# A change to a kernel

A Trainium2 kernel in raw Bass. Each change is traced through the code before it is run; then its result is given, and at the end why.

## The inputs

From the reference program:

~~~python
D_MODEL = 1024
BATCH = 1
SEQ = 256
DEPTH = 2
DEC_BATCH = 1
DEC_SEQ = 64
PAST_LEN = 128
CHUNK = 64
Q_BLOCK = 128
HEAD_DIM = 64
MIX_WIDTH = D_MODEL
H_MEM = 4
MEM_WIDTH = H_MEM * HEAD_DIM
SELF_WIDTH = MIX_WIDTH - MEM_WIDTH
H_A = SELF_WIDTH // (2 * HEAD_DIM)
H_B = SELF_WIDTH // HEAD_DIM
N_MEM = 256
N_BUCKETS = 32
REL_MAX_DIST = 128
D_FF = ((8 * D_MODEL // 3 + 127) // 128) * 128
N_A = DEPTH // 2
N_B = DEPTH - N_A
EPS = 1e-6
NEG_INF = -1e30
SCALE = HEAD_DIM ** -0.5
kernel_name = 'yoco_diff_fox_streaming_step'
~~~

The reference program's inputs, by name, type and shape:

~~~text
x_prompt: float32 [1, 256, 1024]
x_sample: float32 [1, 64, 1024]
mem_prompt: float32 [1, 256, 1024]
cache_a_k: float32 [1, 1, 128, 6, 2, 64]
cache_a_v: float32 [1, 1, 128, 6, 128]
cache_b_k: float32 [1, 128, 12, 64]
cache_b_v: float32 [1, 128, 12, 64]
cache_b_logf: float32 [1, 128, 12]
cache_mem_k: float32 [2, 1, 256, 4, 64]
cache_mem_v: float32 [2, 1, 256, 4, 64]
rel_table: float32 [32, 6]
g_ffn1: float32 [2, 1024]
w_ffn1_in: float32 [2, 1024, 5632]
w_ffn1_out: float32 [2, 2816, 1024]
g_attn: float32 [2, 1024]
g_ffn2: float32 [2, 1024]
w_ffn2_in: float32 [2, 1024, 5632]
w_ffn2_out: float32 [2, 2816, 1024]
w_out: float32 [2, 1024, 1024]
g_mem: float32 [2, 1024]
w_mkv: float32 [2, 1024, 512]
g_qm: float32 [2, 64]
g_km: float32 [2, 64]
w_in_a: float32 [1, 1024, 2560]
g_qa: float32 [1, 64]
g_ka: float32 [1, 64]
lam_q1: float32 [1, 64]
lam_k1: float32 [1, 64]
lam_q2: float32 [1, 64]
lam_k2: float32 [1, 64]
g_sub: float32 [1, 128]
w_in_b: float32 [1, 1024, 1024]
g_qb: float32 [1, 64]
g_kv: float32 [1024]
w_kv: float32 [1024, 1548]
b_f: float32 [12]
g_kb: float32 [64]
~~~

## The kernel

This version passes the check below. Parts that the changes do not touch are left out, as marked.

~~~python
import math
from contextlib import ExitStack
import concourse.bass as bass
import numpy as np
from concourse import mybir
F32 = mybir.dt.float32
F32R = mybir.dt.float32r
ALU = mybir.AluOpType
ACT = mybir.ActivationFunctionType
AX = mybir.AxisListType
P = 128
D = 1024
KD = D // P
D_FF = 2816
KF = D_FF // P
ROWS_P, ROWS_S, PAST, N_MEM = 256, 64, 128, 256
R = ROWS_P + ROWS_S
HD = 64
H_A, H_B, H_MEM = 6, 12, 4
N_BUCKETS = 32
EPS = 1e-6
SCALE = HD ** -0.5
NEG = -1e30
# ... lines 24 to 37 left out
PAIR0, TILE0, XN0 = {}, {}, {}
_n = _t = _x = 0
for _name, _pairs, _tiles, _xs in STAGES:
    PAIR0[_name], TILE0[_name], XN0[_name] = _n, _t, _x
    _n, _t, _x = _n + _pairs, _t + _tiles, _x + _xs
NEXT = {a[0]: b[0] for a, b in zip(STAGES, STAGES[1:])}
KIND = {"mkv": BLK, "in": BLK, "out": BLK_OUT, "pa": BLK, "pb": BLK, "wo": BLK, "kv": BLK}
# ... lines 45 to 63 stand in the diff
    at, table = 0, {}
    for name, n in sizes:
        table[name] = (at, n)
        at += n
    return table, at
EARLY_AT, EARLY = offsets([("gain", NGAIN), ("ones_d", 1), ("eps", 1), ("ident", P)])
SELECT_AT, SELECT = offsets([("selq", 14 + P), ("selo", 15 + P), ("spread", 8 * P)])
LATE_AT, LATE = offsets([("causal", 256), ("zero", 1), ("bf", H_B), ("clf", H_B)])
CHUNKED = [(0, 0, 0, 0, 64), (1, 0, 64, 128, 128), (2, 0, 192, 256, 192), (3, 1, 0, 512, 256), (4, 1, 256, 768, 192)]
# ... lines 73 to 79 stand in the diff
    units.append(dict(kind="mem_s", tile=6, q=[6, 7], segs=[(4, 0, 0, 0, 256), (4, 1, 0, 512, 256)],
                      turn=[(0, 0, 0), (128, 1, 0), (512, 0, 128), (640, 1, 128)], turned=(256, 256)))
    for t in (6, 7):
        units.append(dict(kind="mem", tile=t, q=[t] * 4,
                          segs=[(c, c // 2, 256 * (c % 2), 256 * c, 256) for c in range(4)],
                          turn=[(0, 0, 0), (128, 1, 0), (256, 0, 128), (384, 1, 128),
                                (512, 0, 256), (640, 1, 256), (768, 0, 384), (896, 1, 384)],
                          turned=(512, 512)))
    return units
STORED = {"in1": 16 * 6, "in2": 16 * 7}
UNITS = [attention_units(0), attention_units(1)]
NU = len(UNITS[0])
EW = 1024
DEC = 832
DEC_HI = 640
def encoder_kernel(nc, a):
    ctx = ExitStack()
    with ctx:
        def sb(name, shape, dt=F32, where=ctx):
            return where.enter_context(nc.sbuf_tensor(name, shape, dt))
        def sem(name):
            return ctx.enter_context(nc.semaphore(name))
        raw = [sb(f"raw{s}", [P, BLK]) for s in range(2)]
        whi = [sb(f"whi{s}", [P, BLK], F32R) for s in range(2)]
# ... lines 104 to 114 stand in the diff
            hlo = sb("hlo", [P, KF, R], F32R, region)
        with ExitStack() as region:
            wf_hi = sb("wf_hi", [P, WF], F32R, region)
            wf_lo = sb("wf_lo", [P, WF], F32R, region)
# ... lines 119 to 123 left out
        mixhi = sb("mixhi", [P, KD, R], F32R)
        mixlo = sb("mixlo", [P, KD, R], F32R)
# ... lines 126 to 132 left out
        with ExitStack() as region:
# ... lines 134 to 141 left out
            up = sb("up", [P, 2, R], F32, region)
            hid = sb("hid", [P, 2, R], F32, region)
            lz = sb("lz", [P, 3, H_B], F32, region)
            lt = sb("lt", [P, 6, 3, H_B], F32, region)
# ... lines 146 to 153 stand in the diff
            bias8 = sb("bias8", [P, H_A, 256], F32, region)
        kbT = sb("kbT", [P, 6, R])
        vrow = sb("vrow", [P, 3, 768])
        ckT = sb("ckT", [P, 6, PAST])
        cv = sb("cv", [P, 768])
# ... lines 159 to 161 left out
        cmv = sb("cmv", [P, 2, N_MEM])
        ssum = sb("ssum", [P, R])
        r = sb("r", [P, R])
        rs = sb("rs", [64, R], F32R)
        early = sb("early", [P, EARLY])
        select = sb("select", [P, SELECT], F32R)
# ... lines 168 to 174 stand in the diff
        lf = sb("lf", [P, 3, H_B])
        lf8 = sb("lf8", [P, 4, H_B])
        lf8_hi = sb("lf8_hi", [P, 3 * H_B + P], F32R)
# ... lines 178 to 180 left out
        banks = [ctx.enter_context(nc.psum_tensor(f"bank{i}", [P, 512], F32)) for i in range(6)]
        aux = [banks[4], banks[5]]
        OB = ctx.enter_context(nc.psum_tensor("outs", [P, 1024], F32))
        MS, HS = OB[:, 0:512], OB[:, 512:1024]
# ... lines 185 to 187 left out
        ident, gain, ones_d, epsc = (part(early, EARLY_AT, n) for n in ("ident", "gain", "ones_d", "eps"))
        selq, selo, spread = (part(select, SELECT_AT, n) for n in ("selq", "selo", "spread"))
        causal, zero, bfb, clf = (part(late, LATE_AT, n) for n in ("causal", "zero", "bf", "clf"))
        def out_tile_of(t):
            return qk[:, t if t < 6 else t + 6, :]
        def pair_of(column):
            return spread[:, column * P:(column + 1) * P]
# ... lines 195 to 198 left out
        acc_ready = sem("acc_ready")
# ... lines 200 to 207 left out
        hsq_ready = sem("hsq_ready")
        hsq_raw = sem("hsq_raw")
        hlo_ready = sem("hlo_ready")
        hstat = sem("hstat")
        hr_ready = sem("hr_ready")
        aux_ready = sem("aux_ready")
        aux_free = sem("aux_free")
# ... lines 215 to 217 left out
        hl_ready = sem("hl_ready")
        s_ready = sem("s_ready")
# ... lines 220 to 227 stand in the diff
        av_done = sem("av_done")
# ... lines 229 to 234 stand in the diff
        d_turns = sem("d_turns")
        dec_hi = sem("dec_hi")
# ... lines 237 to 269 left out
        def _(sp):
# ... lines 271 to 290 left out
            for q in range(4):
                sp.dma_start(raw[0][:, 512 * q:512 * (q + 1)], a["w_mkv"][0][:, 512 * q:512 * (q + 1)]
                             ).then_inc(d_piece[q] if q < 3 else landed[0], 16)
                sp.dma_start(memt[:, 2 * q:2 * q + 2], mem_v[:, 2 * q:2 * q + 2]).then_inc(d_mem[q], 16)
            sp.dma_start(raw[1][:], a["w_mkv"][1]).then_inc(landed[1], 16)
            load_stage("mkv1")
            sp.dma_start(x[:], a["xT"].rearrange("(k p) r -> p k r", p=P)).then_inc(d_x, 16)
            load_stage("in0")
            sp.dma_start(ckT[:], a["cakT"].rearrange("(k p) r -> p k r", p=P)).then_inc(d_cache_a, 16)
            sp.dma_start(cv[:], a["cav"]).then_inc(d_cache_a, 16)
            sp.dma_start(cmk[:], a["cmkT"][0].rearrange("(k p) r -> p k r", p=P)).then_inc(d_cache_a, 16)
            sp.dma_start(cmv[:], a["cmv"][0].rearrange("(k p) r -> p k r", p=P)).then_inc(d_cache_a, 16)
            for layer in range(2):
                st = f"mkv{layer}"
                sp.wait_ge(aux_free, AUX0[st] + 4)
                store(a["o_mkT"][layer].rearrange("(k p) r -> p k r", p=P), kmT[:, layer])
                store(a["o_mv"][layer].rearrange("(k p) r -> p k r", p=P), vm[:, layer])
# ... lines 308 to 314 stand in the diff
            sp.wait_ge(av_done, NU)
            sp.dma_start(ckT[:], a["cbkT"].rearrange("(k p) r -> p k r", p=P)).then_inc(d_cache_b, 16)
            sp.dma_start(cv[:], a["cbv"]).then_inc(d_cache_b, 16)
            sp.dma_start(cmk[:], a["cmkT"][1].rearrange("(k p) r -> p k r", p=P)).then_inc(d_cache_b, 16)
            sp.dma_start(cmv[:], a["cmv"][1].rearrange("(k p) r -> p k r", p=P)).then_inc(d_cache_b, 16)
            sp.dma_start(wf[:], a["wf"]).then_inc(d_cache_b, 16)
# ... lines 321 to 323 left out
            sp.wait_ge(acc_free, TILE0["kv"] + 12)
            store(a["o_bvT"].rearrange("(k p) r -> p k r", p=P), vT[:])
            load_stage("in2", 1)
            sp.wait_ge(aux_free, AUX0["dec"])
# ... lines 328 to 343 left out
        def _(pe):
            mm = nc.tensor.matmul
# ... lines 346 to 355 left out
            def row_norm(stage, w):
                g = NORM[stage]
                pe.wait_ge(ssum_step, KD * (g + 1))
                if g >= 1:
                    pe.wait_ge(r_ready, g)
                mm(MS[:, 0:w], ones_d[:].broadcast_to([P, P]), ssum[:, 0:w], start=True, stop=True).then_inc(ms_ready, 1)
            def wait_acc(t, depth=4):
                if not isinstance(t, int) or t >= depth:
                    pe.wait_ge(acc_free, t - depth + 1)
            def head_stat(hn, j, w):
# ... lines 366 to 374 stand in the diff
                mm(HS[:, 0:w], sel, s_lo[:, 0:w], start=False,
                   stop=j == s_n - 1).then_inc(hstat, 1)
            def wait_aux(f):
                if f >= 2:
                    pe.wait_ge(aux_free, f - 1)
            def head_broadcast(hn, f0, w, tiles=None):
                idx, s_n, _ = HNORM[hn]
# ... lines 382 to 392 stand in the diff
                for lo, n in chunks:
                    for v0 in range(0, tiles, 4):
# ... lines 395 to 401 left out
            def projection(stage, w, groups, tiles, xin=(xhi, xlo), norm_at=0, after=None):
                n0, t0, x0 = PAIR0[stage], TILE0[stage], XN0[stage]
# ... lines 404 to 424 left out
            def ffn_in(stage, stats=None, tail=None):
                n0, t0, x0 = PAIR0[stage], TILE0[stage], XN0[stage]
# ... lines 427 to 454 left out
            def ffn_out(stage):
                n0, t0 = PAIR0[stage], TILE0[stage]
# ... lines 457 to 475 left out
            def attention(layer, after_first=None):
                units, u0 = UNITS[layer], NU * layer
                def scores(i):
# ... lines 479 to 482 left out
                    last_of = {seg[1]: n for n, seg in enumerate(unit["segs"])}
                    for n, (c, b, at, _, keys) in enumerate(unit["segs"]):
                        first = n == 0 or unit["segs"][n - 1][1] != b
# ... lines 486 to 489 left out
                        fox = unit["kind"] == "fox"
# ... lines 491 to 498 left out
                        else:
# ... lines 500 to 502 left out
                            else:
                                mm(out[:, 0:PAST], stationary, ckT[:, t, :], start=not fox, stop=not fox)
                                last = mm(out[:, PAST:keys], stationary, k[:, ROWS_P:R], start=not fox, stop=True)
                        if last_of[b] == n:
# ... lines 507 to 522 stand in the diff
                    t, w = unit["tile"], pt[:, u % 2, :]
                    pe.wait_ge(pt_first, u + 1)
                    pe.wait_ge(pt_second, u + 1)
                    if u >= 1:
                        pe.wait_ge(o_taken, u)
                    own = slice(t * P, (t + 1) * P)
# ... lines 529 to 546 stand in the diff
                    after_first()
# ... lines 548 to 564 stand in the diff
                    elif layer == 0:
                        pe.wait_ge(sub_lo, k + 1)
                    else:
                        pe.wait_ge(mix_lo, 3 + k + 1)
                for j in range(8):
                    pair, slot, col = j // 4, (j // 2) % 2, j % 2
# ... lines 571 to 578 stand in the diff
                        wh, wl = whi[slot][:, w0:w0 + P], wlo[slot][:, w0:w0 + P]
                        mm(acc, wh, mixhi[:, k, :], start=n == 0, stop=False)
                        mm(acc, wh, mixlo[:, k, :], start=False, stop=False)
                        last = mm(acc, wl, mixhi[:, k, :], start=False, stop=n == 7)
                    last.then_inc(acc_ready, 1)
# ... lines 584 to 587 left out
            mm(banks[4][0:H_A, 0:NREL + 1], table[:], hot[:], start=True, stop=True).then_inc(trel_ready, 1)
# ... lines 589 to 598 left out
            def tail_mkv(layer, st):
                pe.wait_ge(bias_in, 1)
                pe.wait_ge(acc_free, TILE0[st] + 4)
# ... lines 602 to 606 left out
            def after_pa(j):
                if 10 <= j < 16:
                    head_broadcast("pa_q", AUX0["pa_q"], R, [j - 10])
            projection("pa", R, [("pa_q", 0, 2), ("pa_k", 6, 3)], 20, after=after_pa)
# ... lines 611 to 617 stand in the diff
            ffn_in("in1")
            ffn_out("out1")
            projection("kv", R, [("kv", 0, 2)], 12)
            wait_aux(AUX0["kv"])
# ... lines 622 to 644 left out
            def decays(j):
# ... lines 646 to 650 left out
                def add(out, chunk, at, w, first, last):
# ... lines 652 to 678 left out
        def _(act):
# ... lines 680 to 689 left out
            def inverse_root(src, np_, w, out_sem, n, tmp=(rt0, rt1, rt2)):
# ... lines 691 to 693 left out
                nc.scalar.activation(t2_, src, ACT.Ln, bias=epsc[0:np_, :]).then_inc(root, 1)
                act.wait_ge(root, roots[0] + 1)
                nc.scalar.activation(t0_, t2_, ACT.Exp, scale=-0.5).then_inc(root, 1)
                act.wait_ge(root, roots[0] + 2)
                nc.scalar.activation(t1_, t0_, ACT.Square).then_inc(root, 1)
                roots[0] += 3
                last_root[:] = [out_sem, n]
            def row_norm(stage, w):
                nc.scalar.preload_act_table_set("natural_log_exp_and_others")
                act.wait_ge(ms_ready, NORM[stage] + 1)
# ... lines 704 to 719 stand in the diff
            def stream_square(g, k, src, w):
                if g or k >= 2:
                    act.wait_ge(ssum_step, KD * g + k - 1)
                nc.scalar.activation(sq[:, k % 2, 0:w], src, ACT.Square).then_inc(sq_ready, 1)
            def projection(stage, w, groups, tiles, dst, roots_at, late_split=False, early_split=False,
                           after=None):
                n0, t0 = PAIR0[stage], TILE0[stage]
# ... lines 727 to 744 left out
            def ffn_in(stage, after_first=None, tail=None):
                n0, t0 = PAIR0[stage], TILE0[stage]
# ... lines 747 to 775 left out
            def ffn_out(stage, gname, xn):
                n0, t0 = PAIR0[stage], TILE0[stage]
# ... lines 778 to 797 left out
            def mix_out(stage, layer, gname, xn):
                n0, t0 = PAIR0[stage], TILE0[stage]
# ... lines 800 to 806 left out
            def attention(layer, after_first):
                units, u0 = UNITS[layer], NU * layer
                nc.scalar.preload_act_table_set("natural_log_exp_and_others")
                def exps(i, bank):
# ... lines 811 to 836 stand in the diff
                    else:
# ... lines 838 to 861 stand in the diff
            for q in range(4):
                act.wait_ge(d_piece[q] if q < 3 else landed[0], 16)
                nc.scalar.activation(whi[0][:, 512 * q:512 * (q + 1)], raw[0][:, 512 * q:512 * (q + 1)], ACT.Copy
# ... lines 865 to 928 left out
        def _(dve):
            tt, stt, ts = nc.vector.tensor_tensor, nc.vector.scalar_tensor_tensor, nc.vector.tensor_scalar
            chain = [0]
            def link(ins):
                ins.then_inc(dve_chain, 1)
                chain[0] += 1
                dve.wait_ge(dve_chain, chain[0])
            def f32(t):
                return t.bitcast(F32)
# ... lines 938 to 953 left out
            def head_root(hn, w, tmp=(rt0, rt1, rt2)):
                idx = HNORM[hn][0]
                if idx:
                    dve.wait_ge(aux_ready, HEAD_READ[hn])
                v, t0_ = newton(HS[0:64, 0:w], 64, w, tmp)
                val = tmp[1]
                link(tt(val[0:64, 0:w], v, t0_, ALU.mult))
                link(nc.vector.tensor_copy(rs[:, 0:w], val[0:64, 0:w]))
                tt(rs[32:64, 0:w], val[32:64, 0:w], f32(rs[32:64, 0:w]), ALU.subtract).then_inc(hr_ready, 1)
            def head_scale(hn, f0, dst, g, w, tiles=None):
                for j in range(HNORM[hn][1]) if tiles is None else tiles:
                    dve.wait_ge(aux_ready, f0 + j + 1)
                    stt(out=dst(j), in0=dst(j), scalar=g(j), in1=aux[(f0 + j) % 2][:, 0:w],
                        op0=ALU.mult, op1=ALU.mult).then_inc(aux_free, 1)
# ... lines 968 to 1010 left out
            def ffn_in(stage, after_first=None, tail=None):
                n0, t0 = PAIR0[stage], TILE0[stage]
# ... lines 1013 to 1042 left out
            def ffn_out(stage, gname, xn):
                n0, t0 = PAIR0[stage], TILE0[stage]
# ... lines 1045 to 1064 left out
            def mix_out(stage, layer, gname, xn):
                n0, t0 = PAIR0[stage], TILE0[stage]
                for j in range(8):
                    pair, slot, col = j // 4, (j // 2) % 2, j % 2
                    dve.wait_ge(acc_ready, t0 + j + 1)
                    tt(x[:, j, :], banks[(t0 + j) % 4][:, 0:R], x[:, j, :], ALU.add).then_inc(acc_free, 1)
                    dve.wait_ge(xn_hi, XN0[xn] + j + 1)
                    input_lo(x[:, j, :], GAIN[gname] + j, j, R)
                    if col == 1:
# ... lines 1074 to 1091 stand in the diff
                        elif unit["kind"] == "fox":
                            add = causal[:, low:low + keys]
# ... lines 1094 to 1149 stand in the diff
                            o = OB[half, 0:n * P].rearrange("p (c e r) -> p c e r", c=n, e=2)
# ... lines 1151 to 1173 stand in the diff
            for q in range(4):
                if q < 3:
                    dve.wait_ge(piece_hi, q + 1)
                else:
                    dve.wait_ge(hi_ready[0], 1)
                tt(wlo[0][:, 512 * q:512 * (q + 1)], raw[0][:, 512 * q:512 * (q + 1)],
                   f32(whi[0][:, 512 * q:512 * (q + 1)]), ALU.subtract).then_inc(piece_lo if q < 3 else lo_ready[0], 1)
                inputs_lo("mkv0", "mem0", lambda k: memt[:, k, :], N_MEM, tiles=(2 * q, 2 * q + 1))
# ... lines 1182 to 1293 left out
        def _(pool):
# ... lines 1295 to 1306 left out
            def head_squares_lo(hn, src, w, written, count, tiles=None):
                for j in range(HNORM[hn][1]) if tiles is None else tiles:
                    s = HNORM[hn][2] + j
                    pool.wait_ge(written, count(j))
                    if s >= 1:
                        pool.wait_ge(hlo_ready, s)
                    nc.gpsimd.tensor_tensor(hsq[:, 0:w], src(j), src(j), ALU.mult).then_inc(hsq_raw, 1)
                    pool.wait_ge(hsq_raw, s + 1)
                    if s >= 2:
                        pool.wait_ge(hstat, s - 1)
                    pool.wait_ge(hsq_ready, s + 1)
# ... lines 1318 to 1353 stand in the diff
                        nc.gpsimd.tensor_tensor(mixlo[:, 6:8, ROWS_P:R], qk[:, 12:14, ROWS_P:R],
                                                mixhi[:, 6:8, ROWS_P:R].bitcast(F32), ALU.subtract).then_inc(mix_lo, 1)
                    else:
# ... lines 1357 to 1366 stand in the diff
            head_squares_lo("mkv0", lambda j: kmT[:, 0, j, :], N_MEM, acc_free, lambda j: TILE0["mkv0"] + j + 1)
            pool.wait_ge(bias_in, 1)
            pool.dma_start(scratch.rearrange("p h x -> h p x"),
                           trel[:].unsqueeze(1).broadcast_to([H_A, 64, NREL + 1])).then_inc(d_scratch, 16)
# ... lines 1371 to 1373 left out
            row = H_A * (NREL + 1)
            shifted = bass.AP(scratch.tensor, 63, [[row - 1, 64], [NREL + 1, H_A], [1, 256]])
            for half in range(2):
# ... lines 1377 to 1386 stand in the diff
            head_squares_lo("kv", lambda j: kbT[:, j, :], R, acc_free, lambda j: TILE0["kv"] + j + 1)
            add_squares(5, R)
            pool.wait_ge(av_done, NU)
# ... lines 1390 to 1402 stand in the diff
           "o_lf": (R, H_B), "o_mkT": (2, 256, N_MEM), "o_mv": (2, N_MEM, 256)}
OUT_NAMES = list(OUTPUTS)
def _t5_bucket(rel):
    half = N_BUCKETS // 2
# ... lines 1407 to 1412 left out
def _constants():
# ... lines 1414 to 1416 left out
    sel = np.zeros((P, 14 + P), f)
    selo = np.zeros((P, 15 + P), f)
    def turn(first, middle, keys):
# ... lines 1420 to 1503 left out
~~~

## The check

Each version is built for the chip and then run in the instruction-level simulator with its race detector on. The run must end, and the outputs must be finite and agree with the reference within bounds. A version can fail by a data race, a semaphore race, a deadlock, NaN or inf, wrong values, a read of memory that it has not written, or a refusal by the build. The simulator fills memory that was never written with NaN and refuses most reads of bytes that still belong to an earlier tile. The race detector takes semaphore waits and drains, with what follows from them, as order. Queue order serves between TensorE's matmuls and transposes, except in the row-tile case below; on another engine it does not order a compute instruction's write after an earlier compute instruction's read, whatever the distance. It also counts as data races, when nothing orders them, two engines on one PSUM bank and 32-partition quadrant, reads included; two matmuls from different row tiles of one tiling mode into one bank and quadrant; and two Pool instructions in which different Q7 cores both read or both write the same 16 partitions, the cores being counted from each operand's start partition. A wait on an engine's compute instruction covers its earlier compute instructions. Most reads of SBUF or PSUM bytes last written under another tensor's name are refused, padding included.

## Change 1, to the kernel above

~~~diff
--- before.py
+++ after.py
@@ -45,19 +45,18 @@
 def block_size(stage):
     return KIND[stage.rstrip("0123456789")]
 NORM = {"mkv0": 0, "in0": 1, "pa": 2, "in1": 3, "kv": 4, "pb": 5, "in3": 6}
-HNORM = {"mkv0": (0, 2, 0), "mkv1": (1, 2, 2), "pa_q": (2, 6, 4), "pa_k": (3, 8, 10), "sub": (4, 6, 18),
-         "kv": (5, 6, 24), "pb_q": (6, 6, 30), "pb_m": (7, 2, 36)}
+HNORM = {"mkv0": (0, 2, 0), "mkv1": (1, 2, 2), "pa_q": (2, 6, 4), "pa_k": (3, 8, 10), "sub": (4, 6, None),
+         "kv": (5, 6, 18), "pb_q": (6, 6, 24), "pb_m": (7, 2, 30)}
 AUX0 = {"mkv0": 0}
 AUX0["mkv1"] = AUX0["mkv0"] + 2 + 2
 AUX0["pa_q"] = AUX0["mkv1"] + 2 + 2
 AUX0["pa_v"] = AUX0["pa_q"] + 6
 AUX0["pa_k"] = AUX0["pa_v"] + 6
-AUX0["sub"] = AUX0["pa_k"] + 8
-AUX0["kv"] = AUX0["sub"] + 6
+AUX0["kv"] = AUX0["pa_k"] + 8
 AUX0["dec"] = AUX0["kv"] + 1 + 6 + 1 + 6
 AUX0["pb_q"] = AUX0["dec"] + 2
 AUX0["pb_m"] = AUX0["pb_q"] + 6
-HEAD_READ = {"mkv1": AUX0["mkv1"], "pa_q": AUX0["pa_q"], "pa_k": AUX0["pa_v"], "sub": AUX0["sub"],
+HEAD_READ = {"mkv1": AUX0["mkv1"], "pa_q": AUX0["pa_q"], "pa_k": AUX0["pa_v"], "sub": AUX0["kv"],
              "kv": AUX0["kv"], "pb_q": AUX0["pb_q"], "pb_m": AUX0["pb_m"]}
 WF = KD * H_B + P - H_B
 def offsets(sizes):
@@ -73,7 +72,12 @@
 def attention_units(layer):
     units = []
     for t in range(6):
-        units.append(dict(kind="fox" if layer else "diff", tile=t, q=[t] * 5, segs=CHUNKED,
+        if layer == 0:
+            units.append(dict(kind="diff", tile=t, q=[t] * 5, segs=CHUNKED,
+                              turn=[(0, 0, 0), (128, 1, 64), (256, 2, 128), (384, 2, 256),
+                                    (512, 3, 192), (640, 3, 320), (768, 4, 384), (896, 4, 448)]))
+            continue
+        units.append(dict(kind="fox", tile=t, q=[t] * 5, segs=CHUNKED,
                           turn=[(0, 0, 0), (128, 0, 128), (256, 0, 256), (384, 1, 0),
                                 (512, 0, 384), (640, 1, 128), (768, 1, 256), (896, 1, 384)],
                           turned=(512, 512)))
@@ -104,11 +108,9 @@
         wlo = [sb(f"wlo{s}", [P, BLK], F32R) for s in range(2)]
         x = sb("x", [P, KD, R])
         with ExitStack() as region:
-            sqs_hi = sb("sqs_hi", [P, 6, R], F32R, region)
+            ew = sb("ew", [P, 3, EW], F32, region)
+            sqs = sb("sqs", [P, 6, R], F32, region)
         xhi = sb("xhi", [P, KD, R], F32R)
-        with ExitStack() as region:
-            sqs_lo = sb("sqs_lo", [P, 6, R], F32R, region)
-            sqs = sb("sqs", [P, R], F32, region)
         xlo = sb("xlo", [P, KD, R], F32R)
         with ExitStack() as region:
             hhi = sb("hhi", [P, KF, R], F32R, region)
@@ -146,8 +148,10 @@
             wf = sb("wf", [P, WF], F32, region)
             sq = sb("sq", [P, 2, R], F32, region)
             hsq = sb("hsq", [P, R], F32, region)
-        ew = sb("ew", [P, 2, EW])
         pt = sb("pt", [P, 2, EW])
+        dg = sb("dg", [P, 2, 5, HD])
+        idd = sb("idd", [P, HD])
+        sb("pad", [P, 1344])
         hsq_hi = sb("hsq_hi", [P, 2, R], F32R)
         hsq_lo = sb("hsq_lo", [P, 2, R], F32R)
         with ExitStack() as region:
@@ -168,7 +172,6 @@
         late = sb("late", [P, LATE])
         gsub = sb("gsub", [P, 1])
         lam = sb("lam", [P, 4])
-        mx = sb("mx", [P, 2, 5])
         nb = sb("nb", [P, 2, 5])
         sm = sb("sm", [P, 2, 5])
         rc = sb("rc", [P, 2, 5])
@@ -220,8 +223,7 @@
         s_taken = sem("s_taken")
         exp_done = sem("exp_done")
         rc_ready = sem("rc_ready")
-        w_first = sem("w_first")
-        w_second = sem("w_second")
+        w_ready = sem("w_ready")
         pt_ready = sem("pt_ready")
         pt_first = sem("pt_first")
         pt_second = sem("pt_second")
@@ -229,6 +231,10 @@
         o_taken = sem("o_taken")
         mix_hi = sem("mix_hi")
         mix_lo = sem("mix_lo")
+        sub_square = sem("sub_square")
+        sub_stat = sem("sub_stat")
+        sub_row = sem("sub_row")
+        sub_scaled = sem("sub_scaled")
         sub_hi = sem("sub_hi")
         sub_lo = sem("sub_lo")
         zeroed = sem("zeroed")
@@ -308,7 +314,7 @@
             load_stage("out0")
             load_stage("pa")
             load_stage("wo0")
-            sp.wait_ge(aux_free, AUX0["sub"])
+            sp.wait_ge(aux_free, AUX0["kv"])
             store(a["o_akT"].rearrange("(k p) r -> p k r", p=P), qk[:, 6:12])
             store(a["o_avT"].rearrange("(k p) r -> p k r", p=P), vT[:])
             load_stage("in1")
@@ -366,9 +372,9 @@
                 idx, s_n, s0 = HNORM[hn]
                 if j == 0 and idx >= 1:
                     pe.wait_ge(hr_ready, idx)
-                sel = selo[:, 15 - j:143 - j] if hn == "sub" else selq[:, 14 - 2 * j:142 - 2 * j]
+                sel = selq[:, 14 - 2 * j:142 - 2 * j]
                 s = s0 + j
-                s_hi, s_lo = (sqs_hi[:, j], sqs_lo[:, j]) if hn == "sub" else (hsq_hi[:, s % 2], hsq_lo[:, s % 2])
+                s_hi, s_lo = hsq_hi[:, s % 2], hsq_lo[:, s % 2]
                 pe.wait_ge(hsq_ready, s + 1)
                 mm(HS[:, 0:w], sel, s_hi[:, 0:w], start=j == 0, stop=False)
                 pe.wait_ge(hlo_ready, s + 1)
@@ -382,11 +388,7 @@
                 pe.wait_ge(hr_ready, idx + 1)
                 for j in range(s_n) if tiles is None else tiles:
                     wait_aux(f0 + j)
-                    if hn == "sub":
-                        sel = spread[0:64, HD * j:HD * j + 1].broadcast_to([64, P])
-                    else:
-                        sel = pair_of(j)[0:64]
-                    mm(aux[(f0 + j) % 2][:, 0:w], sel, rs[:, 0:w], start=True, stop=True
+                    mm(aux[(f0 + j) % 2][:, 0:w], pair_of(j)[0:64], rs[:, 0:w], start=True, stop=True
                        ).then_inc(aux_ready, 1)
             def turn_values(f0, src, tiles, chunks):
                 f = f0
@@ -507,16 +509,22 @@
                             last.then_inc(s_ready, 1)
                 def turns_of(i):
                     unit, u = units[i], u0 + i
+                    e = u % 3
                     for n, (at, b, to) in enumerate(unit["turn"]):
                         half = len(unit["turn"]) // 2
                         if n == 0:
-                            pe.wait_ge(w_first, u + 1)
-                            if u >= 1:
-                                pe.wait_ge(pt_first, u)
-                                pe.wait_ge(pt_second, u)
+                            pe.wait_ge(w_ready, 2 * u + 1)
+                            taken = u - 1 if unit["kind"] == "diff" else u
+                            if taken >= 1:
+                                pe.wait_ge(pt_first, taken)
+                                pe.wait_ge(pt_second, taken)
                         if n == half:
-                            pe.wait_ge(w_second, u + 1)
-                        last = nc.tensor.transpose(aux[b][:, to:to + P], ew[:, u % 2, at:at + P], ident[:])
+                            pe.wait_ge(w_ready, 2 * u + 2)
+                        if unit["kind"] == "diff":
+                            last = mm(aux[u % 2][:, to:to + HD], ew[:, e, at:at + P], dg[:, u % 2, b, :],
+                                      start=True, stop=True)
+                        else:
+                            last = nc.tensor.transpose(aux[b][:, to:to + P], ew[:, e, at:at + P], ident[:])
                     last.then_inc(pt_ready, 1)
                 def values(i):
                     unit, u = units[i], u0 + i
@@ -529,18 +537,36 @@
                     if unit["kind"] == "mem_s":
                         for q in range(2):
                             for c in range(2):
-                                last = mm(OB[:, 512 + q * P:512 + (q + 1) * P], cmv[:, c, q * P:(q + 1) * P],
+                                last = mm(OB[:, q * P:(q + 1) * P], cmv[:, c, q * P:(q + 1) * P],
                                           w[:, 512 * c + q * P:512 * c + (q + 1) * P], start=c == 0, stop=c == 1)
                     elif unit["kind"] == "mem":
                         own = slice((t - 6) * P, (t - 5) * P)
                         mm(OB[:, 0:512], vm[:, layer, 0, own], w[:, 0:512], start=True, stop=False)
                         last = mm(OB[:, 0:512], vm[:, layer, 1, own], w[:, 512:1024], start=False, stop=True)
                     else:
-                        mm(OB[:, 0:512], vrow[:, 0, own], w[:, 0:512], start=True, stop=False)
-                        mm(OB[:, 256:512], vrow[:, 1, own], w[:, 512:768], start=False, stop=True)
-                        mm(OB[:, 512:640], cv[:, own], w[:, 768:896], start=True, stop=False)
-                        last = mm(OB[:, 512:640], vrow[:, 2, own], w[:, 896:1024], start=False, stop=True)
+                        q = HD if unit["kind"] == "diff" else P
+                        mm(OB[:, 0:4 * q], vrow[:, 0, own], w[:, 0:4 * q], start=True, stop=False)
+                        mm(OB[:, 2 * q:4 * q], vrow[:, 1, own], w[:, 4 * q:6 * q], start=False, stop=True)
+                        mm(OB[:, 4 * q:5 * q], cv[:, own], w[:, 6 * q:7 * q], start=True, stop=False)
+                        last = mm(OB[:, 4 * q:5 * q], vrow[:, 2, own], w[:, 7 * q:8 * q], start=False, stop=True)
                     last.then_inc(av_done, 1)
+                def sub_stats(t):
+                    if t == 0:
+                        pe.wait_ge(hr_ready, HNORM["sub"][0])
+                    pe.wait_ge(sub_square, t + 1)
+                    mm(HS[:, 0:R], selo[:, 15 - t:143 - t].bitcast(F32), sqs[:, t, :], start=t == 0, stop=t == 5
+                       ).then_inc(sub_stat, 1)
+                def sub_rows(tiles):
+                    for t in tiles:
+                        if t == 0:
+                            pe.wait_ge(hr_ready, HNORM["sub"][0] + 1)
+                            pe.wait_ge(s_taken, 16)
+                        if t == 2:
+                            pe.wait_ge(s_taken, 18)
+                        if t >= 4:
+                            pe.wait_ge(sub_scaled, t - 3)
+                        mm(banks[(2 + t) % 4][:, 0:R], spread[0:64, HD * t:HD * t + 1].broadcast_to([64, P]),
+                           rs[:, 0:R], start=True, stop=True).then_inc(sub_row, 1)
                 scores(0)
                 scores(1)
                 if after_first:
@@ -548,17 +574,15 @@
                 for i in range(len(units)):
                     turns_of(i)
                     scores(i + 2)
+                    if layer == 0 and i == 8:
+                        sub_rows((4, 5))
                     values(i)
+                    if layer == 0 and 1 <= i <= 6:
+                        sub_stats(i - 1)
                     if layer == 0 and i == 7:
-                        for h in range(H_A):
-                            head_stat("sub", h, R)
-                if layer == 0:
-                    pe.wait_ge(pt_first, NU)
-                    pe.wait_ge(pt_second, NU)
-                    head_broadcast("sub", AUX0["sub"], R)
+                        sub_rows(range(4))
             def mix_out(stage, layer):
                 n0, t0 = PAIR0[stage], TILE0[stage]
-                order = [6, 7, 0, 1, 2, 3, 4, 5] if layer == 0 else range(KD)
                 def mixed(k):
                     if k >= 6:
                         pe.wait_ge(mix_lo, 9 * layer + k - 4)
@@ -571,8 +595,10 @@
                     if col == 0:
                         pe.wait_ge(lo_ready[slot], n0 + pair + 1)
                     wait_acc(t0 + j)
+                    if layer == 0 and j < 4:
+                        pe.wait_ge(sub_scaled, 3 + j)
                     acc = banks[(t0 + j) % 4][:, 0:R]
-                    for n, k in enumerate(order):
+                    for n, k in enumerate(range(KD)):
                         if j == 0:
                             mixed(k)
                         w0 = k * 256 + col * P
@@ -611,7 +637,7 @@
             pe.wait_ge(acc_free, TILE0["pa"] + 20)
             turn_values(AUX0["pa_v"], vT, 6, V_CHUNKS)
             head_broadcast("pa_k", AUX0["pa_k"], R)
-            pe.wait_ge(aux_free, AUX0["sub"])
+            pe.wait_ge(aux_free, AUX0["kv"])
             pe.wait_ge(d_cache_a, 64)
             attention(0)
             mix_out("wo0", 0)
@@ -704,16 +730,17 @@
                 inverse_root(MS[:, 0:w], P, w, r_ready, NORM[stage] + 1)
             def head_root(hn, w, **tmp):
                 idx, s_n, s0 = HNORM[hn]
-                if hn != "sub":
+                if hn == "sub":
+                    act.wait_ge(sub_stat, s_n)
+                else:
                     nc.scalar.preload_act_table_set("natural_log_exp_and_others")
-                act.wait_ge(hstat, s0 + s_n)
+                    act.wait_ge(hstat, s0 + s_n)
                 inverse_root(HS[0:64, 0:w], 64, w, hr_ready, idx + 1, **tmp)
             def head_square(hn, j, src, w):
                 s = HNORM[hn][2] + j
-                if s >= 2 and hn != "sub":
+                if s >= 2:
                     act.wait_ge(hstat, s - 1)
-                dst = sqs_hi[:, j] if hn == "sub" else hsq_hi[:, s % 2]
-                nc.scalar.activation(dst[:, 0:w], src, ACT.Square).then_inc(hsq_ready, 1)
+                nc.scalar.activation(hsq_hi[:, s % 2, 0:w], src, ACT.Square).then_inc(hsq_ready, 1)
             def input_hi(src, dst, gname, k):
                 nc.scalar.activation(dst, src, ACT.Identity,
                                      scale=gain[:, GAIN[gname] + k:GAIN[gname] + k + 1]).then_inc(xn_hi, 1)
@@ -811,26 +838,29 @@
                     if i >= len(units):
                         return
                     unit, u = units[i], u0 + i
-                    e = u % 2
                     act.wait_ge(s_taken, 2 * u + bank + 1)
                     for n, (_, b, _, at, keys) in enumerate(unit["segs"]):
                         if b == bank:
-                            v = ew[:, e, at:at + keys]
-                            last = nc.scalar.activation(v, v, ACT.Exp, bias=nb[:, e, n:n + 1], scale=SCALE,
-                                                        accum_out=sm[:, e, n:n + 1])
+                            v = ew[:, u % 3, at:at + keys]
+                            last = nc.scalar.activation(v, v, ACT.Exp, bias=nb[:, u % 2, n:n + 1], scale=-1.0,
+                                                        accum_out=sm[:, u % 2, n:n + 1])
                     last.then_inc(exp_done, 1)
                 def copy_first(i):
-                    u, w = u0 + i, units[i]["turned"][0]
+                    unit, u = units[i], u0 + i
                     act.wait_ge(pt_ready, u + 1)
                     if u >= 2:
                         act.wait_ge(av_done, u - 1)
-                    nc.scalar.activation(pt[:, u % 2, 0:w], aux[0][:, 0:w], ACT.Copy).then_inc(pt_first, 1)
+                    if unit["kind"] == "diff":
+                        src, w = aux[u % 2], 256
+                    else:
+                        src, w = aux[0], unit["turned"][0]
+                    nc.scalar.activation(pt[:, u % 2, 0:w], src[:, 0:w], ACT.Copy).then_inc(pt_first, 1)
                 def out_hi(i):
                     unit, u = units[i], u0 + i
                     t = unit["tile"]
                     act.wait_ge(o_taken, u + 1)
                     if unit["kind"] == "diff":
-                        head_square("sub", t, out_tile_of(t), R)
+                        nc.scalar.activation(sqs[:, t, :], out_tile_of(t), ACT.Square).then_inc(sub_square, 1)
                     elif unit["kind"] == "mem_s":
                         nc.scalar.activation(mixhi[:, 6:8, ROWS_P:R], qk[:, 12:14, ROWS_P:R], ACT.Copy
                                              ).then_inc(mix_hi, 1)
@@ -838,24 +868,27 @@
                         w = R if unit["kind"] == "fox" else ROWS_P
                         nc.scalar.activation(mixhi[:, t, 0:w], out_tile_of(t)[:, 0:w], ACT.Copy
                                              ).then_inc(mix_hi, 1)
+                def sub_tiles_hi(tiles):
+                    for t in tiles:
+                        act.wait_ge(sub_scaled, t + 1)
+                        nc.scalar.activation(mixhi[:, t, :], out_tile_of(t), ACT.Copy).then_inc(sub_hi, 1)
                 exps(0, 0)
                 exps(0, 1)
                 exps(1, 0)
-                exps(1, 1)
                 after_first()
                 for i in range(len(units)):
+                    if layer == 0 and i == 7:
+                        head_root("sub", R)
+                    exps(i + 1, 1)
+                    if layer == 0 and i == 8:
+                        sub_tiles_hi(range(3))
                     copy_first(i)
-                    exps(i + 2, 0)
                     if i >= 1:
                         out_hi(i - 1)
-                    exps(i + 2, 1)
-                    if layer == 0 and i == 8:
-                        head_root("sub", R)
+                    exps(i + 2, 0)
+                if layer == 0:
+                    sub_tiles_hi(range(3, 6))
                 out_hi(len(units) - 1)
-                if layer == 0:
-                    for t in range(6):
-                        act.wait_ge(aux_free, AUX0["sub"] + t + 1)
-                        nc.scalar.activation(mixhi[:, t, :], out_tile_of(t), ACT.Copy).then_inc(sub_hi, 1)
             hu0 = {"out0": 0, "out1": 8, "out2": 16, "out3": 24}
             act.dma_start(early[:], a["early"]).then_inc(d_early, 16)
             act.wait_ge(d_early, 16)
@@ -1074,18 +1107,16 @@
                         split_lo(slot, n0 + pair + 1, BLK)
             def attention(layer, after_first):
                 units, u0 = UNITS[layer], NU * layer
-                def maxima(i):
+                def maxima(i, bank):
                     if i >= len(units):
                         return
                     unit, u = units[i], u0 + i
-                    e = u % 2
-                    if u >= 2:
-                        dve.wait_ge(pt_ready, u - 1)
-                    last_of = {seg[1]: n for n, seg in enumerate(unit["segs"])}
-                    first = 0
+                    if bank == 0 and u >= 3:
+                        dve.wait_ge(pt_ready, u - 2)
+                    dve.wait_ge(s_ready, 2 * u + bank + 1)
                     for n, (c, b, at, to, keys) in enumerate(unit["segs"]):
-                        if n == first:
-                            dve.wait_ge(s_ready, 2 * u + b + 1)
+                        if b != bank:
+                            continue
                         low = 192 - 64 * (c if c < 4 else 2)
                         if unit["kind"] == "diff":
                             add = bias8[:, unit["tile"], low:low + keys]
@@ -1094,56 +1125,39 @@
                         else:
                             add = zero[:, 0:1].broadcast_to([P, keys])
                         last = nc.vector.tensor_tensor_reduce(
-                            out=ew[:, e, to:to + keys], in0=banks[2 * (u % 2) + b][:, at:at + keys], in1=add,
-                            scale=1.0, scalar=NEG / SCALE, op0=ALU.add, op1=ALU.max, accum_out=mx[:, e, n:n + 1])
-                        if n == last_of[b]:
-                            link(last)
-                            ts(nb[:, e, first:n + 1], mx[:, e, first:n + 1], -SCALE, None, ALU.mult
-                               ).then_inc(s_taken, 1)
-                            first = n + 1
-                def normalise(i):
+                            out=ew[:, u % 3, to:to + keys], in0=banks[2 * (u % 2) + b][:, at:at + keys], in1=add,
+                            scale=-SCALE, scalar=-NEG, op0=ALU.add, op1=ALU.min, accum_out=nb[:, u % 2, n:n + 1])
+                    last.then_inc(s_taken, 1)
+                def invert(i, bank):
                     if i >= len(units):
                         return
                     unit, u = units[i], u0 + i
-                    e = u % 2
-                    n0 = sum(seg[1] == 0 for seg in unit["segs"])
-                    n1 = len(unit["segs"])
-                    sign = lam[:, 1:2] if unit["kind"] == "diff" else None
-                    dve.wait_ge(exp_done, 2 * u + 1)
-                    link(nc.vector.reciprocal(rc[:, e, 0:n0], sm[:, e, 0:n0]))
-                    if sign is not None:
-                        link(ts(rc[:, e, 0:n0], rc[:, e, 0:n0], sign, None, ALU.mult))
-                    for n in range(n0):
-                        _, _, _, at, keys = unit["segs"][n]
-                        v = ew[:, e, at:at + keys]
-                        last = ts(v, v, rc[:, e, n:n + 1], None, ALU.mult)
-                    last.then_inc(w_first, 1)
-                    dve.wait_ge(exp_done, 2 * u + 2)
-                    last = nc.vector.reciprocal(rc[:, e, n0:n1], sm[:, e, n0:n1])
-                    if sign is not None:
-                        link(last)
-                        last = ts(rc[:, e, n0:n1], rc[:, e, n0:n1], sign, None, ALU.mult)
-                    last.then_inc(rc_ready, 1)
+                    own = [n for n, seg in enumerate(unit["segs"]) if seg[1] == bank]
+                    n0, n1 = own[0], own[-1] + 1
+                    dve.wait_ge(exp_done, 2 * u + bank + 1)
+                    nc.vector.reciprocal(rc[:, u % 2, n0:n1], sm[:, u % 2, n0:n1]).then_inc(rc_ready, 1)
                 def copy_second(i):
-                    u, w = u0 + i, units[i]["turned"][1]
+                    unit, u = units[i], u0 + i
                     dve.wait_ge(pt_ready, u + 1)
                     if u >= 2:
                         dve.wait_ge(av_done, u - 1)
-                    nc.vector.tensor_copy(pt[:, u % 2, 512:512 + w], aux[1][:, 0:w]).then_inc(pt_second, 1)
+                    if unit["kind"] == "diff":
+                        dst, src = pt[:, u % 2, 256:512], aux[u % 2][:, 256:512]
+                    else:
+                        w = unit["turned"][1]
+                        dst, src = pt[:, u % 2, 512:512 + w], aux[1][:, 0:w]
+                    nc.vector.tensor_copy(dst, src).then_inc(pt_second, 1)
                 def out_tile(i):
                     unit, u = units[i], u0 + i
                     t = unit["tile"]
                     dve.wait_ge(av_done, u + 1)
                     if unit["kind"] == "diff":
-                        o = OB[:, 0:640].rearrange("p (c e r) -> p c e r", c=5, e=2)
-                        dst = out_tile_of(t).rearrange("p (c r) -> p c r", c=5)
-                        link(nc.vector.tensor_copy(dst, o[:, :, 0]))
-                        tt(dst, o[:, :, 1], dst, ALU.add).then_inc(o_taken, 1)
+                        nc.vector.tensor_copy(out_tile_of(t), OB[:, 0:R]).then_inc(o_taken, 1)
                         return
                     for h in range(2):
                         half = slice(HD * h, HD * h + HD)
                         if unit["kind"] == "mem_s":
-                            o = OB[half, 512:768].rearrange("p (c e r) -> p c e r", c=2, e=2)
+                            o = OB[half, 0:256].rearrange("p (c e r) -> p c e r", c=2, e=2)
                             dst = qk[half, 12:14, ROWS_P:R]
                         else:
                             n = 5 if unit["kind"] == "fox" else 4
@@ -1151,23 +1165,35 @@
                             dst = out_tile_of(t)[half, 0:64 * n].rearrange("p (c r) -> p c r", c=n)
                         last = nc.vector.tensor_copy(dst, o[:, :, h])
                     last.then_inc(o_taken, 1)
-                maxima(0)
-                maxima(1)
+                def sub_scale(tiles):
+                    for t in tiles:
+                        dve.wait_ge(sub_row, t + 1)
+                        o = out_tile_of(t)
+                        stt(out=o, in0=o, scalar=gsub[:, 0:1], in1=banks[(2 + t) % 4][:, 0:R],
+                            op0=ALU.mult, op1=ALU.mult).then_inc(sub_scaled, 1)
+                if layer == 0:
+                    link(tt(idd[:], ident[:, 0:HD], ident[:, HD:P], ALU.add))
+                    link(ts(idd[:], idd[:], lam[:, 1:2], None, ALU.mult))
+                maxima(0, 0)
+                maxima(0, 1)
+                maxima(1, 0)
                 after_first()
-                normalise(0)
+                invert(0, 0)
+                maxima(1, 1)
+                invert(0, 1)
                 for i in range(len(units)):
                     copy_second(i)
-                    normalise(i + 1)
-                    maxima(i + 2)
+                    invert(i + 1, 0)
+                    maxima(i + 2, 0)
+                    if layer == 0 and i == 7:
+                        head_root("sub", R)
+                    invert(i + 1, 1)
+                    maxima(i + 2, 1)
                     out_tile(i)
-                if layer == 0:
-                    head_root("sub", R)
-                    head_scale("sub", AUX0["sub"], out_tile_of, lambda t: gsub[:, 0:1], R)
-                    for t in range(6):
-                        dve.wait_ge(sub_hi, t + 1)
-                        tt(mixlo[:, t, :], out_tile_of(t), f32(mixhi[:, t, :]), ALU.subtract).then_inc(sub_lo, 1)
-            nc.vector.memset(mx[:], 0.0)
-            nc.vector.memset(sm[:], 1.0)
+                    if layer == 0 and i == 7:
+                        sub_scale(range(3))
+                    if layer == 0 and i == 8:
+                        sub_scale(range(3, 6))
             nc.vector.memset(vrow[64:128, 2, :], 0.0)
             nc.vector.memset(f32(lf8_hi[:]), 0.0)
             nc.vector.memset(f32(lf8_lo[:]), 0.0)
@@ -1318,36 +1344,35 @@
                     nc.gpsimd.tensor_tensor(hsq_lo[:, s % 2, 0:w], hsq[:, 0:w],
                                             hsq_hi[:, s % 2, 0:w].bitcast(F32), ALU.subtract
                                             ).then_inc(hlo_ready, 1)
-            def sub_squares(t):
-                s = HNORM["sub"][2] + t
-                pool.wait_ge(hlo_ready, s)
-                nc.gpsimd.tensor_tensor(sqs[:], out_tile_of(t), out_tile_of(t), ALU.mult).then_inc(hsq_raw, 1)
-                pool.wait_ge(hsq_raw, s + 1)
-                pool.wait_ge(hsq_ready, s + 1)
-                nc.gpsimd.tensor_tensor(sqs_lo[:, t], sqs[:], sqs_hi[:, t].bitcast(F32), ALU.subtract
-                                        ).then_inc(hlo_ready, 1)
             def clear_pads():
                 for lo in (64, 448, 960):
                     nc.gpsimd.memset(ew[:, :, lo:lo + 64], 0.0)
             def attention(layer):
                 units, u0 = UNITS[layer], NU * layer
-                def normalise_second(i):
+                def normalise(i):
                     if i >= len(units):
                         return
                     unit, u = units[i], u0 + i
-                    e = u % 2
-                    pool.wait_ge(rc_ready, u + 1)
-                    for n, (_, b, _, at, keys) in enumerate(unit["segs"]):
-                        if b == 1:
-                            v = ew[:, e, at:at + keys]
-                            last = nc.gpsimd.tensor_scalar(v, v, rc[:, e, n:n + 1], None, ALU.mult)
-                    last.then_inc(w_second, 1)
+                    if unit["kind"] == "diff" and u >= 2:
+                        pool.wait_ge(pt_ready, u - 1)
+                    for bank in range(2):
+                        own = [n for n, seg in enumerate(unit["segs"]) if seg[1] == bank]
+                        pool.wait_ge(rc_ready, 2 * u + bank + 1)
+                        if unit["kind"] == "diff":
+                            n0, n1 = own[0], own[-1] + 1
+                            last = nc.gpsimd.tensor_tensor(
+                                dg[:, u % 2, n0:n1], idd[:].unsqueeze(1).broadcast_to([P, n1 - n0, HD]),
+                                rc[:, u % 2, n0:n1].unsqueeze(2).broadcast_to([P, n1 - n0, HD]), ALU.mult)
+                        else:
+                            for n in own:
+                                _, _, _, at, keys = unit["segs"][n]
+                                v = ew[:, u % 3, at:at + keys]
+                                last = nc.gpsimd.tensor_scalar(v, v, rc[:, u % 2, n:n + 1], None, ALU.mult)
+                        last.then_inc(w_ready, 1)
                 def out_lo(i):
                     unit, u = units[i], u0 + i
                     t = unit["tile"]
                     if unit["kind"] == "diff":
-                        pool.wait_ge(o_taken, u + 1)
-                        sub_squares(t)
                         return
                     pool.wait_ge(mix_hi, 3 * layer + i - (6 if layer == 0 else 0) + 1)
                     if unit["kind"] == "mem_s":
@@ -1357,10 +1382,19 @@
                         w = R if unit["kind"] == "fox" else ROWS_P
                         nc.gpsimd.tensor_tensor(mixlo[:, t, 0:w], out_tile_of(t)[:, 0:w],
                                                 mixhi[:, t, 0:w].bitcast(F32), ALU.subtract).then_inc(mix_lo, 1)
-                normalise_second(0)
+                def sub_tiles_lo(tiles):
+                    for t in tiles:
+                        pool.wait_ge(sub_hi, t + 1)
+                        nc.gpsimd.tensor_tensor(mixlo[:, t, :], out_tile_of(t), mixhi[:, t, :].bitcast(F32),
+                                                ALU.subtract).then_inc(sub_lo, 1)
+                normalise(0)
                 for i in range(len(units)):
-                    normalise_second(i + 1)
-                    out_lo(i)
+                    normalise(i + 1)
+                    if i >= 1:
+                        out_lo(i - 1)
+                if layer == 0:
+                    sub_tiles_lo(range(6))
+                out_lo(len(units) - 1)
             for dst, src in const_loads:
                 pool.dma_start(dst[:], src).then_inc(d_const, 16)
             add_squares(0, N_MEM)
@@ -1377,10 +1411,11 @@
                 pool.dma_start(bias8[64 * half:64 * half + 64], shifted).then_inc(d_bias, 16)
             add_squares(2, R)
             pool.wait_ge(acc_ready, TILE0["pa"])
-            clear_pads()
             nc.gpsimd.memset(qz[:], 0.0).then_inc(zeroed, 1)
             head_squares_lo("pa_q", lambda j: qk[:, j, :], R, acc_free, lambda j: TILE0["pa"] + j + 1)
             head_squares_lo("pa_k", lambda j: qk[:, 6 + j, :], R, acc_free, lambda j: TILE0["pa"] + 6 + j + 1)
+            pool.wait_ge(acc_ready, TILE0["pa"] + 20)
+            clear_pads()
             attention(0)
             add_squares(3, R)
             add_squares(4, R)
@@ -1390,13 +1425,14 @@
             pool.dma_start(turns[:], a["turns"]).then_inc(d_turns, 16)
             pool.wait_ge(acc_ready, TILE0["pb"])
             nc.gpsimd.memset(dec[:].bitcast(F32), 0.0).then_inc(zeroed, 1)
-            clear_pads()
             nc.gpsimd.memset(qz[:, 0:4], 0.0)
             head_squares_lo("pb_q", lambda j: qk[:, j, :], R, acc_free, lambda j: TILE0["pb"] + j + 1, range(5))
             pool.wait_ge(aux_ready, AUX0["dec"] + 2)
             nc.gpsimd.memset(qz[:, 4:8], 0.0).then_inc(zeroed, 1)
             head_squares_lo("pb_q", lambda j: qk[:, j, :], R, acc_free, lambda j: TILE0["pb"] + j + 1, [5])
             head_squares_lo("pb_m", lambda j: qk[:, 6 + j, :], R, acc_free, lambda j: TILE0["pb"] + 6 + j + 1)
+            pool.wait_ge(acc_ready, TILE0["pb"] + 8)
+            clear_pads()
             attention(1)
             add_squares(6, R)
 OUTPUTS = {"o_yT": (D, R), "o_akT": (768, R), "o_avT": (768, R), "o_bkT": (768, R), "o_bvT": (768, R),
~~~

### Trace

1. Hunks in order.
- HNORM, AUX0, HEAD_READ: "sub" leaves the aux and hstat counts; AUX0["kv"] takes the old value of AUX0["sub"].
- attention_units: diff units get turn entries (at, dg index, column), 64 columns each.
- SBUF: ew becomes [P,3,EW] in a closed region with sqs, both under xhi and xlo; dg, idd and pad are new; mx is gone.
- Semaphores: w_ready replaces w_first and w_second; four sub_* are new.
- SP and PE waits on AUX0["sub"] are renamed.
- PE: head_stat and head_broadcast drop "sub"; turns_of multiplies by dg into aux[u % 2]; values narrows OB; sub_stats uses HS; sub_rows uses banks 0 to 3; mix_out waits on sub_scaled.
- ACT: exps use ew[u % 3]; copy_first reads aux[u % 2] for diff; sub squares go to sqs; loop reordered.
- DVE: maxima per bank writes nb; invert, idd and sub_scale are new; copy_second reads aux[u % 2] for diff; memsets of mx and sm are removed.
- Pool: normalise builds dg; sub_tiles_lo is new; clear_pads moves later.

2. Counts. AUX0: mkv1 4, pa_q 8, pa_v 14, pa_k 20, kv 28, equal to the old "sub" of 28. The six aux fills of "sub" vanish on PE (head_broadcast) and on DVE (head_scale) together. The hstat offsets kv 18, pb_q 24, pb_m 30 follow 10 + 8 = 18. hr_ready still gets its fifth increment from DVE head_root("sub"). The counts agree.

3. Space and overlay. ew takes 12288 B and sqs 7680 B, 19968 B in all; xhi and xlo take 2 × 10240 = 20480 B, so the region fits under them. Removed: ew of 8192 B. Added: dg 2560 + idd 256 + pad 5376 = 8192 B, so the total is unchanged. Who writes ew under its name? maxima writes columns 0:64, 128:256, 256:448, 512:768 and 768:960; clear_pads writes 64:128, 448:512 and 960:1024 in all three slots, after `pool.wait_ge(acc_ready, TILE0["pa"] + 20)`, which covers the PE reads of xhi. PE reads ew after w_ready, a later Pool increment, which covers the memsets. The overlay holds for unit 0.

4. copy_first and copy_second for a diff unit. Before the change ACT read `aux[0][:, 0:w]` (banks[4]) and DVE read `aux[1][:, 0:w]` (banks[5]). Now:
- ACT: `src, w = aux[u % 2], 256`, read as `src[:, 0:w]`, all 128 partitions.
- DVE: `aux[u % 2][:, 256:512]`, all 128 partitions.
aux[u % 2] is a [P, 512] fp32 tensor, 2 KiB a partition, one bank. For u = 0 both engines read banks[4], for u = 1 banks[5], for u = 5 banks[5]. The Trainium skill, "PSUM — Partial Sum Buffer", states that a ScalarE read with a VectorE read on one bank and quadrant collides, also at disjoint columns; the check counts this, reads included.

5. Is one of the two reads ordered after the other at u = 0? Both wait on `pt_ready >= 1`; the av_done wait applies only from u = 2.
- ACT before copy_first(0): exps(0,0), exps(0,1), exps(1,0), after_first, exps(1,1). The highest DVE wait is `s_taken >= 2*1 + 1 + 1 = 4`, given by maxima(1,1). DVE issues maxima(1,1), invert(0,1), then copy_second(0). The wait covers only DVE instructions up to maxima(1,1), so copy_second(0) is not covered.
- DVE before copy_second(0): invert(0,0) waits `exp_done >= 1`, invert(0,1) waits `exp_done >= 2`. These come from exps(0,0) and exps(0,1), both ahead of copy_first(0).
- Through PE: pt_ready 1 follows w_ready 2, rc_ready 2 and exp_done 2, all earlier than either copy. The first waits on pt_first and pt_second are in values(0), after both copies.
- after_first, where given, runs before these copies; its body is left out, but on PE and DVE it cannot wait on a copy that needs pt_ready 1: PE runs its after_first before turns_of(0), and rc_ready 1 comes after DVE's after_first; on ACT it likely holds no such wait.
So ACT's read of banks[4][:, 0:256] and DVE's read of banks[4][:, 256:512] are unordered in all four quadrants.

6. Middle and last diff trip. For u = 3 ACT's last DVE wait is exps(4,1), `s_taken >= 10`, from maxima(4,1) in DVE trip 2, before copy_second(3). DVE's last ACT wait is invert(3,1), `exp_done >= 8`, from exps(3,1) in ACT trip 2. `av_done >= 2` covers the copies of unit 1 only. The same gap exists at u = 5. Every diff unit repeats the conflict.

7. Does unit 0 reach the copies without deadlock? PE scores(0) and scores(1) give s_ready 4; their waits are left out. DVE maxima give s_taken 1, 2, 3; ACT gives exp_done 1, 2, 3; DVE invert(0,0), maxima(1,1), invert(0,1) give rc_ready 2; Pool normalise(0) gives w_ready 2; turns_of(0) has taken = -1, no wait, and gives pt_ready 1. The copies are reached.

8. Turn matmuls. Outputs for a diff unit: columns 0, 64, 128, 256, 192, 320, 384, 448, each 64 wide, covering 0:512 once. Each is a single matmul with start and stop, fp32 operands in SBUF, so cleared bits do no harm. Reuse of aux[u % 2] waits `pt_first, pt_second >= u - 1`, the copies of unit u − 2. At u = 6 (mem_s) taken = 6 covers unit 5. dg[u % 2] is rewritten after `pt_ready >= u - 1`. This part is closed by those waits.

9. values for a diff unit, q = 64. OB[0:256] starts, OB[128:256] accumulates and stops, then OB[256:320] starts in the same bank. The page cited in step 4 warns that a start clears the bits of the whole bank; the first group has ended and its data stays, and the fourth matmul adds onto bits set by the third. out_tile copies OB[:, 0:320], all in the first bank, while sub_stats writes HS in the second. Sound.

10. nb and sm. maxima(u+2, 0) writes nb[u % 2] after invert(u+1, 0) has waited `exp_done >= 2u + 3`, which covers exps(u,1). maxima(2,0) in trip 0 follows `exp_done >= 3`. With the memsets gone, invert reads only columns n0:n1 that exps wrote, all 128 partitions. rc[u % 2] is rewritten by invert(u+2, 0) in trip u+1, after copy_second(u+1) waited on pt_ready, behind w_ready. No fault here.

11. idd. DVE writes it with link before maxima(0,0); Pool reads it after rc_ready 1, a later DVE increment. The writer of lam is left out.

12. Tail. sub_rows(0..3) write banks 2, 3, 0, 1: `s_taken >= 16` frees banks 2 and 3 (unit 7), `>= 18` frees banks 0 and 1 (unit 8). DVE trip 6 gives s_taken 18, and head_root("sub") runs in trip 7 after ACT's root in its trip 7, which needs sub_stat 6 from PE trip 6, which needs sub_square 6 from out_hi(5) in ACT trip 6. No cycle. In mix_out the wait `sub_scaled >= 3 + j` meets tile j + 2 in bank j only if t0 % 4 = 0; STAGES is left out.

13. Weighing. The counts, the overlay and the accumulation groups close on printed lines, and so do the tail waits except for t0 % 4. The one fault found is the pair of reads of aux[u % 2] by ACT and DVE, ordered by no wait on any schedule, first at unit 0 of layer 0 and before any later doubt such as the tail banks. The forecast is a data race on PSUM bank banks[4] between copy_first(0) and copy_second(0).

Verdict before the run: it fails with a data race (chance of passing: 4 in 100).

### Result

The version failed with a data race.

~~~text
PsumBankConflict: PSUM bank conflict (core 0): Activation READ(bank4) and the earlier DVE READ(bank4) both use PSUM bank 4, partitions 0-31, and nothing orders them: the earlier instruction is DVE instruction #315 and engine Activation is only synchronized with DVE instructions through #314.
Prior Instruction I-7995 : DVE TensorCopy wait:S[pt_ready]>=1 out=[dt.float32@pt_set+256:[[2048, 128], [1, 256]]] in=[dt.float32@bank4_set+256:[[512, 128], [1, 256]]]  update:S[pt_second]++1
Current Instruction I-6494 : ACT Activation wait:S[pt_ready]>=1 out=[dt.float32@pt_set:[[2048, 128], [1, 256]]] in=[dt.float32@bank4_set:[[512, 128], [1, 256]], 0, 1, 0] func=ActivationFunctionType.Copy  update:S[pt_first]++1
~~~

## Why change 1 failed

Another version passed the same check. Against the failing version:

~~~diff
--- before.py
+++ after.py
@@ -514,14 +514,13 @@
                         half = len(unit["turn"]) // 2
                         if n == 0:
                             pe.wait_ge(w_ready, 2 * u + 1)
-                            taken = u - 1 if unit["kind"] == "diff" else u
-                            if taken >= 1:
-                                pe.wait_ge(pt_first, taken)
-                                pe.wait_ge(pt_second, taken)
+                            if u >= 1:
+                                pe.wait_ge(pt_first, u)
+                                pe.wait_ge(pt_second, u)
                         if n == half:
                             pe.wait_ge(w_ready, 2 * u + 2)
                         if unit["kind"] == "diff":
-                            last = mm(aux[u % 2][:, to:to + HD], ew[:, e, at:at + P], dg[:, u % 2, b, :],
+                            last = mm(aux[to // 256][:, to % 256:to % 256 + HD], ew[:, e, at:at + P], dg[:, u % 2, b, :],
                                       start=True, stop=True)
                         else:
                             last = nc.tensor.transpose(aux[b][:, to:to + P], ew[:, e, at:at + P], ident[:])
@@ -850,11 +849,8 @@
                     act.wait_ge(pt_ready, u + 1)
                     if u >= 2:
                         act.wait_ge(av_done, u - 1)
-                    if unit["kind"] == "diff":
-                        src, w = aux[u % 2], 256
-                    else:
-                        src, w = aux[0], unit["turned"][0]
-                    nc.scalar.activation(pt[:, u % 2, 0:w], src[:, 0:w], ACT.Copy).then_inc(pt_first, 1)
+                    w = 256 if unit["kind"] == "diff" else unit["turned"][0]
+                    nc.scalar.activation(pt[:, u % 2, 0:w], aux[0][:, 0:w], ACT.Copy).then_inc(pt_first, 1)
                 def out_hi(i):
                     unit, u = units[i], u0 + i
                     t = unit["tile"]
@@ -1142,7 +1138,7 @@
                     if u >= 2:
                         dve.wait_ge(av_done, u - 1)
                     if unit["kind"] == "diff":
-                        dst, src = pt[:, u % 2, 256:512], aux[u % 2][:, 256:512]
+                        dst, src = pt[:, u % 2, 256:512], aux[1][:, 0:256]
                     else:
                         w = unit["turned"][1]
                         dst, src = pt[:, u % 2, 512:512 + w], aux[1][:, 0:w]
~~~

For a diff unit the change let two engines read one PSUM bank. ScalarE's copy_first took `src, w = aux[u % 2], 256`, and VectorE's copy_second took `aux[u % 2][:, 256:512]`. At u = 0 both are banks[4], 512 fp32 columns, one bank, all 128 partitions. I-7995 (DVE) and I-6494 (ACT) both wait on `pt_ready >= 1`. ScalarE's last direct wait on VectorE is `s_taken >= 4`, from maxima(1, 1). Its wait on `pt_ready` reaches one instruction further, through w_ready and rc_ready, to the reciprocal of invert(0, 1), which VectorE issues just before copy_second(0); the message accordingly has ScalarE synchronized through #314, with the copy at #315.

The rule stands in the check and in the Trainium skill, "PSUM — Partial Sum Buffer": two engines on one bank and quadrant collide, reads included, even at disjoint columns. In the passing kernel the copies were equally unordered, but read `aux[0]` and `aux[1]`, two banks.

The repair restores that split: PE writes `aux[to // 256][:, to % 256:to % 256 + HD]`, ScalarE reads `aux[0][:, 0:w]`, VectorE `aux[1][:, 0:256]`. Every unit now fills both banks, so turns_of waits again for `pt_first` and `pt_second` to reach u. This cures the fault. By the same page a chip would be harmed whenever the two reads overlap: error 1004 and mostly wrong data for the readers (not run).

The trace in hindsight. The forecast was right. Steps 4 and 5 decided it: both copies of unit 0 read banks[4], and neither ScalarE's highest direct wait on VectorE, `s_taken >= 4`, nor the chain behind `pt_ready` reaches copy_second(0). The message names that bank and pair. One detail is false: step 3 calls the SBUF total unchanged but leaves out mx, 40 B a partition, which the change also removes; the forecast did not rest on it. Step 5 rested on the left-out after_first bodies, step 7 on the left-out waits of scores; the message shows both copies reached and unordered. Steps 11 (writer of lam) and 12 (t0 % 4) stayed open on left-out lines; the repair leaves idd, sub_rows and mix_out untouched and passes, which settles both for the check. The trace named no second fault.

To carry over. When a change moves the PSUM source of copies that ScalarE and VectorE make after the same wait, work out the bank and quadrant each reads for the first unit. Disjoint columns of one bank and quadrant still need separate banks or quadrants, or waits or drains that order the two engines.
